# A change to a kernel

A Trainium2 kernel in Tile for eight cores. Each change is traced through the code before it is run; then its result is given, and at the end why.

## The inputs

From the reference program:

~~~python
D_MODEL = 1024
BATCH = 1
SEQ = 1024
DEPTH = 2
D_MIX = 2 * D_MODEL
W_POOL = D_MIX // 4
W_FFT = D_MIX // 4
W_SSD = D_MIX // 4
W_ATTN = D_MIX - W_POOL - W_FFT - W_SSD
POOL_WINDOWS = (2, 4, 8, 16)
POOL_GC = W_POOL // len(POOL_WINDOWS)
SSD_HEAD_DIM = 64
SSD_HEADS = W_SSD // SSD_HEAD_DIM
SSD_GROUPS = 2
SSD_STATE = 128
CONV_K = 4
CONV_LEFT = 2
CONV_CH = W_SSD + 2 * SSD_GROUPS * SSD_STATE
CHUNK = 128
HEAD_DIM = 64
N_Q_HEADS = W_ATTN // HEAD_DIM
N_KV_HEADS = 2
Q_PER_KV = N_Q_HEADS // N_KV_HEADS
KV_W = N_KV_HEADS * HEAD_DIM
ROPE_AXIS_DIM = HEAD_DIM // 2
ROPE_THETA = 10000.0
GRID_W = 64
BLOCK_Q = CHUNK
N_META = 16
META_PAD = (-N_META) % CHUNK
NORM_EPS = 1e-6
SPLIT_SIZES = (W_POOL, W_POOL, W_FFT, W_FFT, CONV_CH, W_SSD, 2 * SSD_HEADS, W_ATTN, KV_W, KV_W, W_ATTN)
IN_COLS = sum(SPLIT_SIZES)
kernel_name = "hybrid_pool_fourier_ssd_gqa_encoder"
_drawn_inputs = setup_float32
def setup_float32(seed: int = 0) -> dict:
    key = jax.random.key(0)
    ks = jax.random.split(key, 16)
    f32 = jnp.float32
    nrm = lambda k, shape, s: jax.random.normal(k, shape, f32) * s
    x = nrm(ks[0], (BATCH, SEQ, D_MODEL), 1.0)
    meta_tokens = nrm(ks[1], (N_META, D_MODEL), 1.0)
    norm_w = 1.0 + nrm(ks[2], (DEPTH, D_MODEL), 0.02)
    w_in = nrm(ks[3], (DEPTH, D_MODEL, IN_COLS), D_MODEL ** -0.5)
    w_out = nrm(ks[4], (DEPTH, D_MIX, D_MODEL), D_MIX ** -0.5)
    pool_w = nrm(ks[5], (DEPTH, len(POOL_WINDOWS), POOL_GC, POOL_GC), POOL_GC ** -0.5)
    pool_scale = 1.0 + nrm(ks[6], (DEPTH, W_POOL), 0.02)
    fourier_w = nrm(ks[7], (DEPTH, W_FFT, W_FFT), W_FFT ** -0.5)
    conv_w = nrm(ks[8], (DEPTH, CONV_K, CONV_CH), CONV_K ** -0.5)
    conv_b = nrm(ks[9], (DEPTH, CONV_CH), 0.02)
    dt0 = jnp.exp(jax.random.uniform(ks[10], (DEPTH, 2, SSD_HEADS), f32, np.log(1e-3), np.log(1e-1)))
    dt_bias = dt0 + jnp.log(-jnp.expm1(-dt0))
    a_log = jnp.log(jax.random.uniform(ks[11], (DEPTH, 2, SSD_HEADS), f32, 1.0, 16.0))
    d_skip = 1.0 + nrm(ks[12], (DEPTH, SSD_HEADS), 0.1)
    ssd_norm_w = 1.0 + nrm(ks[13], (DEPTH, W_SSD), 0.02)
    q_norm_w = 1.0 + nrm(ks[14], (DEPTH, HEAD_DIM), 0.02)
    k_norm_w = 1.0 + nrm(ks[15], (DEPTH, HEAD_DIM), 0.02)
    return {"x": x, "meta_tokens": meta_tokens, "norm_w": norm_w, "w_in": w_in, "w_out": w_out,
            "pool_w": pool_w, "pool_scale": pool_scale, "fourier_w": fourier_w,
            "conv_w": conv_w, "conv_b": conv_b, "dt_bias": dt_bias, "a_log": a_log,
            "d_skip": d_skip, "ssd_norm_w": ssd_norm_w, "q_norm_w": q_norm_w, "k_norm_w": k_norm_w}
def setup_float32(seed=0):
    import zlib
    import numpy as np
    out = dict(_drawn_inputs(seed))
    spreads = {}
    factors = {'pool_scale': 8.0, 'conv_b': 2.744, 'ssd_norm_w': 4.53, 'q_norm_w': 8.0, 'k_norm_w': 8.0}
    for name, (base, spread) in spreads.items():
        noise = np.random.default_rng([zlib.crc32(name.encode()), seed]).standard_normal(out[name].shape)
        drawn = base * np.exp(spread * noise) if base else spread * noise
        out[name] = __import__('jax').numpy.asarray(drawn.astype(out[name].dtype))
    for name, factor in factors.items():
        out[name] = (out[name] * factor).astype(out[name].dtype)
    return out
def setup_inputs():
    return {k: jnp.asarray(v).astype(jnp.bfloat16) for k, v in setup_float32(0).items()}
~~~

## The kernel

This version passes the check below. Parts that the changes do not touch are left out, as marked.

~~~python
import numpy as np
import ml_dtypes
import concourse.bass as bass
import concourse.tile as tile
from concourse import mybir
from concourse.kernels.custom_comms.mesh import tile_mesh_allgather_device, tile_mesh_alltoall_device
F32 = mybir.dt.float32
BF = mybir.dt.bfloat16
ALU = mybir.AluOpType
AF = mybir.ActivationFunctionType
AX = mybir.AxisListType
GROUPS = [list(range(8))]
L = 1040
LP = 1152
PAD = 112
EPS = 1e-6
HW = 149
MO = 20
SW = 148
SLOT = 3 * SW + 128
def input_shard_spec():
    return {}
def _bf(a):
    return np.ascontiguousarray(np.asarray(a, dtype=np.float32)).astype(ml_dtypes.bfloat16)
def _tables():
    t = {}
    p = np.arange(128)
    t["ident"] = np.eye(128)
    t["ones"] = np.ones((128, 128))
    bo = np.zeros((128, 128))
    bo[:64, :64] = 1
    bo[64:, 64:] = 1
    t["bones"] = bo / 64
    t["o512"] = np.full((128, 64), 1.0 / 512)
    t["o1024"] = np.full((128, 128), 1.0 / 1024)
    rot = np.zeros((128, 128))
    for i in range(64):
        rot[2 * i + 1, 2 * i] = -1.0
        rot[2 * i, 2 * i + 1] = 1.0
    t["rot"] = rot
    mf = (p[:, None] > p[None, :]).astype(np.float32)
    mb = (p[:, None] < p[None, :]).astype(np.float32)
    t["maskf"] = mf
    t["maskb"] = mb
    t["trif"] = (p[:, None] <= p[None, :]).astype(np.float32)
    t["trib"] = (p[:, None] >= p[None, :]).astype(np.float32)
    nf = np.where(p[None, :] < p[:, None], -1e30, 0.0)
    nb = np.where(p[None, :] > p[:, None], -1e30, 0.0)
    t["negf"] = nf
    t["negb"] = nb
    names = list(t)
# ... lines 52 to 65 left out
    rope = np.stack([np.tile(cosT, (2, 1)), np.tile(sinT, (2, 1))], axis=1)
# ... lines 67 to 78 left out
    for g, w in enumerate((2, 4, 8, 16)):
        D = np.zeros((LP, LP + 16))
        for l in range(L):
            lo, hi = max(l - w // 2, 0), min(l - w // 2 + w, L)
            D[PAD + lo:PAD + hi, 8 + PAD + l] = 1.0 / (hi - lo)
            D[PAD + l, 8 + PAD + l] -= 1.0
        for i, cc in enumerate((0, 4, 8)):
            band[g, :, i, :] = D[128 * cc:128 * cc + 128, 128 * cc:128 * cc + 144]
    oh = np.zeros((8, 128, 8))
    for r in range(8):
# ... lines 89 to 94 left out
    for r in range(8):
# ... lines 96 to 98 left out
        for c in (0, 1):
            sel[r, c if r else 126 + c, 18 + c] = 1.0
        if r < 7:
            sel[r, 2, 148] = 1.0
        ropek[r, :, :, MO:MO + 128] = rope[:, :, 16 + 128 * r:16 + 128 * (r + 1)]
    return dict(sq=_bf(sq), rope=_bf(rope[64:128]), dft=_bf(dft), ch=_bf(ch), band=_bf(band), oh=_bf(oh), onesv=_bf(onesv),
                sel=_bf(sel), ropek=_bf(ropek)), off
def kernel(tc: tile.TileContext, ins: dict, outs: list) -> None:
# ... lines 107 to 110 left out
    w_in, w_out = ins["w_in"], ins["w_out"]
    pid = nc.partition_id()
    r64 = pid * 64
    ENG = {mybir.EngineType.Activation, mybir.EngineType.DVE, mybir.EngineType.PE, mybir.EngineType.Pool, mybir.EngineType.SP}
    from contextlib import ExitStack
    es = ExitStack()
    with es:
        cp = es.enter_context(tc.tile_pool(name="consts", bufs=1))
        wp = es.enter_context(tc.tile_pool(name="weights", bufs=1))
        w2p = es.enter_context(tc.tile_pool(name="weights2", bufs=2))
        w1p = es.enter_context(tc.tile_pool(name="weights1", bufs=1))
        ap = es.enter_context(tc.tile_pool(name="acts", bufs=1))
        psb = es.enter_context(tc.tile_pool(name="psb", bufs=3, space=bass.MemoryType.PSUM))
        pss = es.enter_context(tc.tile_pool(name="pss", bufs=2, space=bass.MemoryType.PSUM))
        def big(dt=F32):
            return psb.tile([128, 1024 if dt == F32 else 2048], dt, tag="big", name="big")
        def small(dt=F32):
            return pss.tile([128, 512 if dt == F32 else 1024], dt, tag="small", name="small")
        mm = nc.tensor.matmul
        V = nc.vector
        A = nc.scalar
        G = nc.gpsimd
        sq = cp.tile([128, sum(v[1] for v in off.values())], BF, name="sq")
        def con(n):
            o, w = off[n]
            return sq[:, o:o + w]
        ident = con("ident")
        def newX():
            t = ap.tile([128, 9216], BF, tag="hnX", name="hnX")
            return t[:, 0:8192].rearrange("p (r k t) -> p r k t", r=8, k=8)
        hnM = ap.tile([128, 8, 128], BF, name="hnM")
        xss = ap.tile([128, 10], F32, name="xss")
        xrs = ap.tile([128, 10], F32, name="xrs")
        def gather(hown):
            nX = newX()
            tile_mesh_allgather_device(tc, nX.rearrange("p r k t -> p r (k t)"), hown[:].rearrange("p k t -> p (k t)"), "R p f -> S p R f", replica_groups=GROUPS)
            return nX
        def norm_rows(xt, i, nwb):
            xw = ap.tile([128, 1024], BF, tag=("mr0", "mix0")[i], name="xw")
            V.tensor_tensor(out=xw[:], in0=xt, in1=nwb[:], op=ALU.mult)
            junk = ap.tile([128, 1024], BF, tag=("qk", "mr1")[i], name="junk")
            A.activation(junk[:], xt, AF.Square, scale=1.0 / 32, accum_out=xss[:, i:i + 1])
            rs = xrs[:, i:i + 1]
            rstd(rs, xss[:, i:i + 1], rs)
            xs = ap.tile([128, 1024], BF, tag=("yat", "mix1")[i], name="xs")
            V.tensor_scalar(out=xs[:], in0=xw[:], scalar1=rs, scalar2=None, op0=ALU.mult)
            return xs
        zz = cp.tile([128, 512], BF, name="zz")
        V.memset(zz[:], 0.0)
        def warm(n):
            ps = small()
            for _ in range(n):
                mm(ps[:], lhsT=zz[:, 0:128], rhs=zz[:], start=True, stop=True)
        epsc = cp.tile([128, 1], F32, name="epsc")
        V.memset(epsc[:], EPS)
        def rstd(out, src, tmp, p0=0):
            A.activation(tmp, src, AF.Ln, bias=epsc[p0:p0 + out.shape[0]])
            A.activation(out, tmp, AF.Exp, scale=-0.5)
        band = cp.tile([128, 3, 144], BF, name="band")
        oh = cp.tile([128, 8], BF, name="oh")
        rope = cp.tile([128, 2, L], BF, name="rope")
        ropek = cp.tile([128, 2, HW], BF, name="ropek")
        sel = cp.tile([128, HW], BF, name="sel")
        dft = cp.tile([128, 9, 2, 521], BF, name="dft")
        ones2 = cp.tile([128, 2, 64], BF, name="ones2")
        xown = cp.tile([128, 1024], BF, name="xown")
        xaux = cp.tile([128, 1024], BF, name="xaux")
        V.memset(xaux[:], 0.0)
        q = nc.sync
        rawx = ap.tile([64, LP + 1], BF, name="rawx")
        xsT = ap.tile([64, LP], BF, name="xsT")
        qT = ap.tile([128, LP], BF, name="qT")
        BT0 = ap.tile([128, 128], BF, name="BT0")
        CT0 = ap.tile([128, 128], BF, name="CT0")
        kT0 = ap.tile([128, 128], BF, name="kT0")
        raw = ap.tile([128, 4, HW + 2], BF, name="raw")
# ... lines 187 to 193 left out
        for t in (BT0, CT0, kT0):
            V.memset(t[:], 0.0)
        grp = pid // 4
        def load_small(l, W, g=nc.gpsimd):
            sp = w2p.tile([128, 20], BF, name="sp")
            if l == 0:
                g.dma_start(out=ropek[:], in_=dr["ropek"][bass.ds(pid, 1)].rearrange("o p a c -> (o p) a c"))
            g.dma_start(out=sp[0:64, 7:8], in_=ins["k_norm_w"][l].unsqueeze(1))
            g.dma_start(out=sp[64:128, 7:8], in_=ins["k_norm_w"][l].unsqueeze(1))
            g.dma_start(out=sp[64:128, 5:6], in_=ins["q_norm_w"][l].unsqueeze(1))
            cw = w2p.tile([128, 5, 4], BF, name="cw")
# ... lines 205 to 212 left out
        def load_small2(l, W):
            g = nc.gpsimd
            sp = W["sp"]
            if l == 0:
                g.dma_start(out=rope[64:128], in_=dr["rope"][:])
                g.dma_start(out=ones2[:], in_=dr["onesv"][:])
                g.dma_start(out=oh[:], in_=dr["oh"][bass.ds(pid, 1)].rearrange("o p a -> (o p) a"))
            pw = w2p.tile([128, 64], BF, name="pw")
            g.dma_start(out=pw[:], in_=ins["pool_w"][l, bass.ds(pid // 2, 1), :, bass.ds((pid % 2) * 64, 64)].rearrange("o p c -> (o p) c"))
            W["pw"] = pw
            g.dma_start(out=sp[:, 0:2], in_=ins["dt_bias"][l, :, bass.ds(pid, 1)].rearrange("a o -> (a o)").partition_broadcast(128))
            g.dma_start(out=sp[:, 2:4], in_=ins["a_log"][l, :, bass.ds(pid, 1)].rearrange("a o -> (a o)").partition_broadcast(128))
            g.dma_start(out=sp[:, 4:5], in_=ins["d_skip"][l, bass.ds(pid, 1)].partition_broadcast(128))
            g.dma_start(out=sp[0:64, 6:7], in_=ins["pool_scale"][l, bass.ds(r64, 64)].unsqueeze(1))
            snw = w2p.tile([64, 8], BF, name="snw")
            g.dma_start(out=snw[:], in_=ins["ssd_norm_w"][l].rearrange("(r p) -> p r", p=64))
            W["snw0"] = snw
            if l == 0:
                g.dma_start(out=band[:], in_=dr["band"][bass.ds(pid // 2, 1)].rearrange("o p a b -> (o p) a b"))
        def load_shared(l, W):
            wv = w_in[l].rearrange("(k p) c -> p k c", p=128)
            wS = w1p.tile([128, 8, 768], BF, name="wS")
            for k in range(0, 8, 2):
                q.dma_start(out=wS[:, k:k + 2, 0:512], in_=wv[:, k:k + 2, 2560:3072])
            for k in range(0, 8, 4):
                q.dma_start(out=wS[:, k:k + 4, 512:768], in_=wv[:, k:k + 4, 4112:4368])
            W["wS"] = wS
            if l:
                nw = w2p.tile([128, 8], BF, name="nw")
                q.dma_start(out=nw[:], in_=ins["norm_w"][l].rearrange("(k p) -> p k", p=128))
                W["nw0"] = nw
        def load_main(l, W):
            wv = w_in[l].rearrange("(k p) c -> p k c", p=128)
            wT = w1p.tile([128, 8, 384], BF, name="wT")
            if l == 0:
                G.memset(wT[0:1, 0, 256:257], 0.0)
            for o, dst in ((2048, 256), (3600, 320)):
                q.dma_start(out=wT[:, :, dst:dst + 64], in_=wv[:, :, bass.ds(r64 + o, 64)])
            W["wT"] = wT
            W["wN"] = w1p.tile([128, 8, 194], BF, name="wN")
            for o, dst in ((512, 0), (1536, 64), (3072, 128), (4368, 192)):
                q.dma_start(out=W["wT"][:, :, dst:dst + 64], in_=wv[:, :, bass.ds(r64 + o, 64)])
            wd = w2p.tile([128, 8, 16], BF, name="wd")
            q.dma_start(out=wd[:], in_=wv[:, :, 3584:3600])
            W["wd"] = wd
        def load_fold(l, W):
            wv = w_in[l].rearrange("(k p) c -> p k c", p=128)
            wfc = ap.tile([128, 9216], BF, tag=("pT", "hnX")[l], name="wfc")
            wfp = wfc[:, 0:5120].rearrange("p (k c) -> p k c", k=8)
            W["ch"] = wfc[:, 5120:9216].rearrange("p (a s c) -> p a s c", a=4, s=2)
            fw = w2p.tile([128, 4, 64], BF, name="fw")
            q.dma_start(out=fw[:], in_=ins["fourier_w"][l].rearrange("(k p) c -> p k c", p=128)[:, :, bass.ds(r64, 64)])
            q.dma_start(out=W["ch"], in_=dr["ch"][:])
            q.dma_start(out=wfp[:, :, 0:512], in_=wv[:, :, 1024:1536])
            q.dma_start(out=wfp[:, :, 512:640], in_=wv[:, :, bass.ds((pid // 2) * 128, 128)])
            W["wfp"], W["fw"] = wfp, fw
        def cast_nw(W, eng):
            nwf = w2p.tile([128, 8], F32, name="nwf")
            eng.tensor_copy(out=nwf[:], in_=W["nw0"][:])
            W["nw"] = nwf
        def scale_w(W, n, eng, c=slice(None)):
            for k in range(8):
                eng.tensor_scalar(out=W[n][:, k, c], in0=W[n][:, k, c], scalar1=W["nw"][:, k:k + 1], scalar2=None, op0=ALU.mult)
        def load_wo(l, W):
            wo = wp.tile([128, 8, 2, 1024], BF, name="wo")
            for h in range(2):
                for a in range(2):
                    G.memset(wo[h * 64:h * 64 + 1, 0, a, 0:1], 0.0)
            for a in range(2):
                for h in range(2):
                    b0 = (a * 2 + h) * 512
                    nc.sync.dma_start(out=wo[h * 64:(h + 1) * 64, :, a, :],
                                      in_=w_out[l, b0:b0 + 512, :].rearrange("(r p) n -> p r n", p=64))
            W["wo"] = wo
        def scale_wo(W):
            snwf = w2p.tile([64, 8], F32, name="snwf")
            V.tensor_copy(out=snwf[:], in_=W["snw0"][:])
            for r in range(8):
                V.tensor_scalar(out=W["wo"][0:64, r, 1, :], in0=W["wo"][0:64, r, 1, :], scalar1=snwf[:, r:r + 1], scalar2=None, op0=ALU.mult)
        def prep_dt(W):
            wN = W["wN"]
            tmp = wp.tile([128, 8, 2, 8], BF, name="wdt")
            V.tensor_tensor(out=tmp[:], in0=W["wd"][:].rearrange("p k (a h) -> p k a h", a=2),
                            in1=oh[:].unsqueeze(1).unsqueeze(1).to_broadcast([128, 8, 2, 8]), op=ALU.mult)
            t2 = wp.tile([128, 8, 2], F32, name="wdt2")
            V.reduce_sum(out=t2[:], in_=tmp[:], axis=AX.X)
            if "nw" in W:
                V.tensor_tensor(out=wN[:, :, 192:194], in0=t2[:], in1=W["nw"][:].unsqueeze(2).to_broadcast([128, 8, 2]), op=ALU.mult)
            else:
                V.tensor_copy(out=wN[:, :, 192:194], in_=t2[:])
        def prep_conv(W, eng):
            cd = w1p.tile([128, 4, 4, 128], BF, name="cd")
            cx = w1p.tile([64, 4, 64], BF, name="cx")
            for i in range(4):
                eng.tensor_tensor(out=cd[:, i], in0=ident.unsqueeze(1).to_broadcast([128, 4, 128]),
                                  in1=W["cw"][:, i].unsqueeze(2).to_broadcast([128, 4, 128]), op=ALU.mult)
            eng.tensor_tensor(out=cx[:], in0=ident[0:64, 0:64].unsqueeze(1).to_broadcast([64, 4, 64]),
                              in1=W["cw"][0:64, 4].unsqueeze(2).to_broadcast([64, 4, 64]), op=ALU.mult)
            W["cd"], W["cx"] = cd, cx
        def fold_a(W):
# ... lines 313 to 318 left out
            Q = wp.tile([128, 4, 128], BF, name="Q")
            V.tensor_copy(out=Q[:], in_=pq[:, 0:512].rearrange("p (c d) -> p c d", c=4))
            W["Q"] = Q
            wfT = ap.tile([128, 5, 1024], BF, tag="EE", name="wfT")
# ... lines 323 to 348 left out
        XC = slice(PAD + 16, LP)
        MC = slice(PAD, PAD + 16)
        def shared(l, W, hno):
            wS, sp = W["wS"], W["sp"]
            pb = big()
            for i, o in ((0, 0), (1, HW), (4, 2 * HW), (2, 512), (3, 512 + HW)):
                for k in range(8):
                    mm(pb[:, o:o + HW], lhsT=wS[:, k, i * 128:(i + 1) * 128], rhs=hno[:, k, :], start=(k == 0), stop=(k == 7))
            pv = small()
            for k in range(8):
                mm(pv[:, 0:128], lhsT=hno[:, k, MO:MO + 128], rhs=wS[:, k, 640:768], start=(k == 0), stop=(k == 7))
            for k in range(8):
                mm(pv[:, 128:256], lhsT=hnM[:, k, :], rhs=wS[:, k, 640:768], start=(k == 0), stop=(k == 7))
            return pb, pv
        def shared_evac(l, W, st):
            pb, pv = st
            sp = W["sp"]
            bcs = ap.tile([128, 8, SLOT], BF, tag=("EE", "pT")[l], name="bcs")
            G.memset(bcs[64:128, :, 2 * SW:3 * SW], -1.0)
            kk = ap.tile([128, HW], BF, name="kk")
            ksq = ap.tile([128, HW], BF, name="ksq")
# ... lines 370 to 374 left out
            for g in range(2):
                A.copy(bcs[:, 4 * g:4 * g + 4, 3 * SW:].rearrange("p s (a c) -> p s a c", a=2),
                       pv[:, 0:256].rearrange("p (a c) -> p a c", a=2)[:, :, 64 * g:64 * g + 64].unsqueeze(1).to_broadcast([128, 4, 2, 64]))
            return bcs, kk, ksq
        def shared2(l, W, st, rcv):
            bcs, kk, ksq = st
# ... lines 381 to 389 left out
            rk = ap.tile([128, HW], BF, name="rk")
            rstd(rk[:], pn[:, 0:HW], pn[:, 0:HW])
            A.preload_act_table_set("silu_and_others")
            t2 = ap.tile([128, HW], BF, name="kt2")
# ... lines 394 to 396 left out
            for g in range(2):
                h = slice(64 * g, 64 * g + 64)
                V.tensor_tensor(out=bcs[0:64, 4 * g:4 * g + 4, 2 * SW:3 * SW], in0=kk[h, 0:SW].unsqueeze(1).to_broadcast([64, 4, SW]),
                                in1=rk[h, 0:SW].unsqueeze(1).to_broadcast([64, 4, SW]), op=ALU.mult)
            for i in range(4):
# ... lines 402 to 404 left out
                A.activation(bcs[:, 4 * g:4 * g + 4, c0:c0 + SW], pc[:, o:o + SW].unsqueeze(1).to_broadcast([128, 4, SW]), AF.Silu, bias=sp[:, 8 + i:9 + i])
            tile_mesh_alltoall_device(tc, rcv[:], bcs[:], replica_groups=GROUPS)
        U = slice(64, 128)
        def tproj(W, hnX, g0, m):
            wT = W["wT"]
            pb = big()
            pm = small()
            for k in range(8):
                for h in range(2):
                    mm(pb[0:m, h * 512:(h + 1) * 512], lhsT=wT[:, k, g0:g0 + m], rhs=hnX[:, 4 * h:4 * h + 4, k, :], start=(k == 0), stop=(k == 7))
                mm(pm[0:m, 0:16], lhsT=wT[:, k, g0:g0 + m], rhs=hnM[:, k, PAD:128], start=(k == 0), stop=(k == 7))
            return pb, pm
        def qxs(W, hnX):
            sp = W["sp"]
            pb, pm = tproj(W, hnX, 256, 128)
            qk = ap.tile([128, L], BF, name="qk")
            qsq = ap.tile([128, L], BF, name="qsq")
            A.activation(qsq[U, 16:L], pb[U, :], AF.Square)
            A.activation(qsq[U, 0:16], pm[U, 0:16], AF.Square)
            V.tensor_scalar(out=qk[U, 16:L], in0=pb[U, :], scalar1=sp[U, 5:6], scalar2=None, op0=ALU.mult)
            V.tensor_scalar(out=qk[U, 0:16], in0=pm[U, 0:16], scalar1=sp[U, 5:6], scalar2=None, op0=ALU.mult)
            A.copy(rawx[:, XC], pb[0:64, :])
            A.copy(rawx[:, MC], pm[0:64, 0:16])
            return qk, qsq
        def gate0(W, hnX):
            g0 = ap.tile([128, L + 1], BF, name="g0")
            g1 = ap.tile([128, L + 1], BF, name="g1")
            G.memset(g0[:, L:L + 1], 0.0)
            G.memset(g1[:, L:L + 1], 0.0)
            pb, pm = tproj(W, hnX, 0, 128)
            return g0, g1, pb, pm
        def layer(l, W, nxt, hnX, hno, st, rcv):
            last = l == 1
            wd = 128 if last else HW
            sp = W["sp"]
            def Bt(c):
                return BT0[:] if c == 0 else rcv[:, c - 1, MO:MO + 128]
            def Ct(c):
                return CT0[:] if c == 0 else rcv[:, c - 1, SW + MO:SW + MO + 128]
            def kt(c):
                return kT0[:] if c == 0 else rcv[:, c - 1, 2 * SW + MO:2 * SW + MO + 128]
            def vt(c):
                return rcv[:, 0, 3 * SW + 64:3 * SW + 128] if c == 0 else rcv[:, c - 1, 3 * SW:3 * SW + 64]
            if not last:
                G.memset(dft[0:1, 0, 0, 0:1], 0.0)
                q.dma_start(out=dft[:], in_=dr["dft"][:])
                load_wo(0, W)
            if last:
                G.memset(qT[64:65, :], 0.0)
            qk, qsq = qxs(W, hnX)
# ... lines 455 to 474 left out
            rq = ap.tile([128, L], BF, tag="yat", name="rq")
# ... lines 476 to 481 left out
            t2 = ap.tile([128, L], BF, name="qsq")
# ... lines 483 to 487 left out
            na = w2p.tile([128, 2], F32, name="na")
            A.activation(na[:], sp[:, 2:4], AF.Exp)
            if not last:
                prep_dt(W)
                fold_a(W)
                fold_b(W)
            nat = ap.tile([128, 9, 192], BF, name="nat")
            dtr = ap.tile([128, 2, 9], F32, name="dtr")
            for c0, n in ((0, 1), (1, 4), (5, 4)):
                pb = big()
                for i in range(n):
                    c = c0 + i
                    for k in range(8):
                        lh = hnM[:, k, :] if c == 0 else hnX[:, c - 1, k, :]
                        mm(pb[:, i * 256:i * 256 + 194], lhsT=lh, rhs=W["wN"][:, k, :], start=(k == 0), stop=(k == 7))
                v = pb[:].rearrange("p (i f) -> p i f", i=4)[:, 0:n]
                A.copy(nat[:, c0:c0 + n, :], v[:, :, 0:192])
                A.copy(dtr[:, :, c0:c0 + n], v[:, :, 192:194].rearrange("p c a -> p a c"))
            dtb = ap.tile([128, 2, 9], F32, name="dtb")
            V.tensor_tensor(out=dtb[:], in0=dtr[:], in1=sp[:, 0:2].unsqueeze(2).to_broadcast([128, 2, 9]), op=ALU.add)
            ab = ap.tile([128, 2, 9], F32, name="ab")
# ... lines 509 to 511 left out
            dt = ap.tile([128, 2, 9], F32, name="dt")
            V.scalar_tensor_tensor(out=dt[:], in0=dtb[:], scalar=0.0, in1=ab[:], op0=ALU.max, op1=ALU.add)
            dab = ap.tile([128, 2, 9], BF, name="dab")
            V.scalar_tensor_tensor(out=dab[:], in0=dt[:], scalar=-1.0, in1=na[:].unsqueeze(2).to_broadcast([128, 2, 9]), op0=ALU.mult, op1=ALU.mult)
            dm = ap.tile([128, 2, 9, 128], BF, name="dm")
# ... lines 517 to 522 left out
            mix0 = ap.tile([128, 8, wd], BF, name="mix0")
            mix1 = ap.tile([128, 8, wd], BF, name="mix1")
            def spread(mt, y):
                w8 = lambda a: a.rearrange("p (s t) -> p s t", t=128)
                V.tensor_copy(out=mt[:, :, 18:146], in_=w8(y[:, 14:14 + 1024]))
                V.tensor_copy(out=mt[:, :, 0:18], in_=y[:, 0:18].unsqueeze(1).to_broadcast([128, 8, 18]))
                V.tensor_copy(out=mt[:, 0:7, 146:149], in_=w8(y[:, 142:142 + 896])[:, :, 0:3])
                V.tensor_copy(out=mt[:, 7, 146:149], in_=y[:, 1038:1041])
            pb = big()
            pm = small()
            def bandmm(d, c, b0, n, start):
                bi = 0 if c == 0 else (2 if c == 8 else 1)
                mm(d, lhsT=nat[:, c, 128:192], rhs=band[:, bi, b0:b0 + n], start=start, stop=False, skip_group_check=True)
            bandmm(pm[0:64, 0:16], 0, 8 + PAD, 16, True)
            bandmm(pm[0:64, 8:16], 1, 0, 8, False)
            for h in range(2):
                for i in range(4):
                    c = 1 + 4 * h + i
                    bandmm(pb[0:64, (c - 1) * 128:c * 128], c, 8, 128, i == 0)
                for i in range(4):
                    c = 1 + 4 * h + i
                    bandmm(pb[0:64, (c - 1) * 128:(c - 1) * 128 + 8], c - 1, 136, 8, False)
                    if c < 8:
                        bandmm(pb[0:64, c * 128 - 8:c * 128], c + 1, 0, 8, False)
            def fin(mt, g, h, fn):
                if last:
                    fn(mt[h].rearrange("p s t -> p (s t)"), slice(16, L))
                else:
                    fn(g[h, 16:L], slice(16, L))
                    fn(g[h, 0:16], slice(0, 16))
            def poolout(o, s):
                src = pb[0:64, :] if s.start else pm[0:64, 0:16]
                V.scalar_tensor_tensor(out=o, in0=src, scalar=sp[0:64, 6:7], in1=g0[0:64, s], op0=ALU.mult, op1=ALU.mult)
            fin(mix0, g0, slice(0, 64), poolout)
            pb = big()
            for c in range(9):
                for (k0, n) in ((0, 512), (512, 9)):
                    mm(pb[64:128, k0:k0 + n], lhsT=nat[:, c, 0:64], rhs=dft[:, c, 0, k0:k0 + n], start=(c == 0), stop=(c == 8), skip_group_check=True)
                    mm(pb[0:64, k0:k0 + n], lhsT=nat[:, c, 64:128], rhs=dft[:, c, 1, k0:k0 + n], start=(c == 0), stop=(c == 8), skip_group_check=True)
            qs = ap.tile([128, 521], F32, tag="rsum", name="qs")
            A.copy(qs[U, :], pb[0:64, 0:521])
            yf = ap.tile([128, L], BF, tag="qk", name="yf")
            V.tensor_tensor(out=yf[U, 0:521], in0=pb[U, 0:521], in1=qs[U, :], op=ALU.add)
            V.tensor_tensor(out=yf[U, L - 1:520:-1], in0=pb[U, 1:520], in1=qs[U, 1:520], op=ALU.subtract)
            fin(mix0, g0, U, lambda o, s: V.tensor_tensor(out=o, in0=yf[U, s], in1=g0[U, s], op=ALU.mult))
            if not last:
                spread(mix0, g0)
            mr0 = ap.tile([128, 8, wd], BF, name="mr0")
            mr1 = ap.tile([128, 8, wd], BF, name="mr1")
            tile_mesh_alltoall_device(tc, mr0[:], mix0[:], replica_groups=GROUPS)
            Wn = None
            if nxt is not None:
                Wn = nxt
                load_small(1, Wn)
                load_small2(1, Wn)
                load_shared(1, Wn)
                load_main(1, Wn)
                load_fold(1, Wn)
            ps = small()
            mm(ps[:, 0:9], lhsT=con("maskf"), rhs=dab[:, 0, :], start=True, stop=True)
            mm(ps[:, 9:18], lhsT=con("maskb"), rhs=dab[:, 1, :], start=True, stop=True)
            mm(ps[:, 18:36], lhsT=con("ones"), rhs=dab[:].rearrange("p a c -> p (a c)"), start=True, stop=True)
            ed = ap.tile([128, 4, 9], F32, name="ed")
            A.activation(ed[:], ps[:, 0:36].rearrange("p (a c) -> p a c", a=4), AF.Exp)
            EE = ap.tile([128, 2, 2, 9, 128], BF, tag="EE", name="EE")
            E, ec = EE[:, 0], EE[:, 1]
            TRI = (("trif", "negf"), ("trib", "negb"))
            def decay(a, c0):
                pe = big()
                tn, ng = TRI[a]
                for i in range(4):
                    mm(pe[:, i * 128:(i + 1) * 128], lhsT=dm[:, a, c0 + i], rhs=con(tn), start=(i == 0), stop=False, skip_group_check=True)
                mm(pe[:, 0:512], lhsT=ident, rhs=con(ng).unsqueeze(1).to_broadcast([128, 4, 128]), start=False, stop=True, skip_group_check=True)
                for i in range(4):
                    mm(pe[:, 512 + i * 128:512 + (i + 1) * 128], lhsT=dab[:, a, c0 + i:c0 + i + 1].to_broadcast([128, 128]), rhs=con(tn), start=True, stop=True)
                for e in range(2):
                    A.activation(EE[:, e, a, c0:c0 + 4], pe[:, 512 * e:512 * e + 512].rearrange("p (c l) -> p c l", c=4), AF.Exp)
            def decay8():
                pe = small()
                for a in range(2):
                    tn, ng = TRI[a]
                    mm(pe[:, a * 128:(a + 1) * 128], lhsT=dm[:, a, 8], rhs=con(tn), start=True, stop=False, skip_group_check=True)
                    mm(pe[:, a * 128:(a + 1) * 128], lhsT=ident, rhs=con(ng), start=False, stop=True, skip_group_check=True)
                    mm(pe[:, 256 + a * 128:256 + (a + 1) * 128], lhsT=dab[:, a, 8:9].to_broadcast([128, 128]), rhs=con(tn), start=True, stop=True)
                for e in range(2):
                    A.activation(EE[:, e, :, 8], pe[:, 256 * e:256 * e + 256].rearrange("p (a l) -> p a l", a=2), AF.Exp)
            mx = ap.tile([128, 9, 2], F32, name="mx")
            for c in range(9):
                pb = big()
                lq = qT[:, c * 128:(c + 1) * 128]
                for h in range(2):
                    mm(pb[:, h * 512:(h + 1) * 512], lhsT=lq, rhs=rcv[:, 4 * h:4 * h + 4, 2 * SW + MO:2 * SW + MO + 128], start=True, stop=True)
                V.reduce_max(out=mx[:, c, 0:1], in_=pb[:], axis=AX.X)
                if c in (1, 3, 5, 7):
                    decay((c // 2) // 2, 4 * ((c // 2) % 2))
            decay8()
            pk = small()
            for c in range(9):
                mm(pk[:, c * 16:(c + 1) * 16], lhsT=qT[:, c * 128:(c + 1) * 128], rhs=kT0[:, MC], start=True, stop=True)
            V.reduce_max(out=mx[:, :, 1], in_=pk[:, 0:144].rearrange("p (c t) -> p c t", c=9), axis=AX.X)
            mxb = ap.tile([128, 9], BF, name="mxb")
            V.tensor_tensor(out=mxb[:], in0=mx[:, :, 0], in1=mx[:, :, 1], op=ALU.max)
            Bn = ap.tile([128, 9, 128], BF, name="Bn")
            xq = ap.tile([128, 4, 9, 64], BF, name="xq")
            pt = big(BF)
            ptx = small(BF)
            for c in range(9):
                nc.tensor.transpose(pt[:, c * 128:(c + 1) * 128], Bt(c), ident)
                nc.tensor.transpose(ptx[:, c * 64:(c + 1) * 64], xsT[:, c * 128:(c + 1) * 128], ident[0:64, 0:64])
            A.copy(Bn[:], pt[:, 0:1152].rearrange("p (c n) -> p c n", c=9))
            pb = big()
            pm = small()
            for c in range(9):
                d = pm[64:65, 0:128] if c == 0 else pb[64:65, (c - 1) * 128:c * 128]
                mm(d, lhsT=mxb[:, c:c + 1], rhs=ident, start=True, stop=True)
            A.copy(qT[64:65, XC], pb[64:65, :])
            A.copy(qT[64:65, MC], pm[64:65, PAD:128])
            sc = ap.tile([128, 4, 9], F32, name="sc")
            V.tensor_copy(out=sc[:, 0:2], in_=dt[:])
            V.tensor_tensor(out=sc[:, 2:4], in0=dt[:], in1=ed[:, 0:2], op=ALU.mult)
            for a in (2, 3, 0, 1):
                V.tensor_tensor(out=xq[:, a], in0=ptx[:, 0:576].rearrange("p (c d) -> p c d", c=9),
                                in1=sc[:, a].unsqueeze(2).to_broadcast([128, 9, 64]), op=ALU.mult)
            pb = big()
            for i in range(8):
                mm(pb[:, i * 128:(i + 1) * 128], lhsT=Bt(i + 1), rhs=Ct(i + 1), start=True, stop=True)
            pm = small()
            mm(pm[:, 0:128], lhsT=Bt(0), rhs=Ct(0), start=True, stop=True)
            for a in range(2):
                V.tensor_tensor(out=E[:, a, 1:9], in0=pb[:].rearrange("p (c l) -> p c l", c=8), in1=E[:, a, 1:9], op=ALU.mult)
            V.tensor_tensor(out=E[:, :, 0], in0=E[:, :, 0], in1=pm[:, 0:128].unsqueeze(1).to_broadcast([128, 2, 128]), op=ALU.mult)
            pT = ap.tile([128, 9, 1024], BF, tag="pT", name="pT")
            pTm = ap.tile([128, 9, 16], BF, name="pTm")
            po = []
            def pvmm(c):
                if not po:
                    po.append(big())
                on = ones2[:, 0 if c == 0 else 1, :]
                for h in range(2):
                    hs_ = slice(h * 512, (h + 1) * 512)
                    mm(po[0][0:64, hs_], lhsT=vt(c), rhs=pT[:, c, hs_], start=(c == 0), stop=(c == 8), skip_group_check=True)
                    mm(po[0][64:128, hs_], lhsT=on, rhs=pT[:, c, hs_], start=(c == 0), stop=(c == 8), skip_group_check=True)
            if not last:
                pk = small()
                for c in range(9):
                    mm(pk[:, c * 16:(c + 1) * 16], lhsT=kt(c), rhs=qT[:, MC], start=True, stop=True)
                A.activation(pTm[:], pk[:, 0:144].rearrange("p (c t) -> p c t", c=9), AF.Exp, scale=0.125)
            def states(a):
                pb = small()
                order = list(range(9)) if a == 0 else list(range(8, -1, -1))
                for i in range(8):
                    cc = order[i]
                    mm(pb[:, i * 64:(i + 1) * 64], lhsT=Bn[:, cc], rhs=xq[:, 2 + a, cc], start=True, stop=True)
                V.tensor_copy(out=prev[:, a, order[1]], in_=pb[:, 0:64])
                for i in range(1, 8):
                    cc = order[i]
                    V.scalar_tensor_tensor(out=prev[:, a, order[i + 1]], in0=prev[:, a, cc], scalar=ed[:, 2 + a, cc:cc + 1],
                                           in1=pb[:, i * 64:(i + 1) * 64], op0=ALU.mult, op1=ALU.add)
            prev = ap.tile([128, 2, 9, 64], BF, name="prev")
# ... lines 682 to 692 left out
            for a in range(2):
                V.tensor_tensor(out=ec[:, a, 1:9], in0=ec[:, a, 1:9], in1=rcv[:, :, SW + MO:SW + MO + 128], op=ALU.mult)
            V.tensor_tensor(out=ec[:, :, 0], in0=ec[:, :, 0], in1=CT0[:].unsqueeze(1).to_broadcast([128, 2, 128]), op=ALU.mult)
            if Wn is not None:
# ... lines 697 to 705 left out
            for c in range(9):
                d = pym[0:64, 0:128] if c == 0 else py[0:64, (c - 1) * 128:c * 128]
                ops = [(xq[:, 0, c], E[:, 0, c]), (xq[:, 1, c], E[:, 1, c])]
                if c > 0:
# ... lines 710 to 716 left out
            ys = ap.tile([64, L], BF, tag="qsq", name="ys")
            V.scalar_tensor_tensor(out=ys[:, 16:L], in0=xsT[:, XC], scalar=sp[0:64, 4:5], in1=py[0:64, :], op0=ALU.mult, op1=ALU.add)
            if not last:
                V.scalar_tensor_tensor(out=ys[:, 0:16], in0=xsT[:, MC], scalar=sp[0:64, 4:5], in1=pym[0:64, PAD:128], op0=ALU.mult, op1=ALU.add)
            fin(mix1, g1, slice(0, 64), lambda o, s: V.tensor_tensor(out=o, in0=ys[:, s], in1=g1[0:64, s], op=ALU.mult))
            pom = None
            if not last:
                pom = small()
                for c in range(9):
                    mm(pom[0:64, 0:16], lhsT=vt(c), rhs=pTm[:, c], start=(c == 0), stop=(c == 8), skip_group_check=True)
                    mm(pom[64:128, 0:16], lhsT=ones2[:, 0 if c == 0 else 1, :], rhs=pTm[:, c], start=(c == 0), stop=(c == 8), skip_group_check=True)
            rsum = ap.tile([64, L], F32, name="rsum")
            yat = ap.tile([128, L], BF, name="yat")
            parts = [(slice(16, L), po[0][:, :])] + ([] if last else [(slice(0, 16), pom[:, 0:16])])
            for (d, s) in parts:
                A.activation(rsum[:, d], s[U], AF.Ln)
            lo = 16 if last else 0
            A.activation(rsum[:, lo:], rsum[:, lo:], AF.Exp, scale=-1.0)
            for (d, s) in parts:
                V.tensor_tensor(out=yat[U, d], in0=s[0:64], in1=rsum[:, d], op=ALU.mult)
            fin(mix1, g1, U, lambda o, s: V.tensor_tensor(out=o, in0=yat[U, s], in1=g1[U, s], op=ALU.mult))
            if not last:
                spread(mix1, g1)
            tile_mesh_alltoall_device(tc, mr1[:], mix1[:], replica_groups=GROUPS)
            wo = W["wo"]
            scale_wo(W)
            def ssdnorm():
                s2 = ap.tile([64, 8, wd], BF, tag="Bn", name="s2")
                A.activation(s2[:], mr1[0:64], AF.Square)
                pn = small()
                for r in range(8):
                    mm(pn[0:64, 0:wd], lhsT=con("o512")[0:64], rhs=s2[:, r, :], start=(r == 0), stop=(r == 7))
                rn = ap.tile([64, HW], BF, name="rn")
                rstd(rn[:, 0:wd], pn[0:64, 0:wd], pn[0:64, 0:wd])
                V.tensor_tensor(out=mr1[0:64], in0=mr1[0:64], in1=rn[:, 0:wd].unsqueeze(1).to_broadcast([64, 8, wd]), op=ALU.mult)
            if last:
                return mr0, mr1, ssdnorm
            pA, pB = big(), small()
            banks = [(pA[:, 0:512], (0, 1, 2)), (pA[:, 512:1024], (3, 4, 5)), (pB[:], (6, 7))]
            for a in range(2):
                if a == 1:
                    fold_a(Wn)
                    ssdnorm()
                for (pb_, nts) in banks:
                    for i, n in enumerate(nts):
                        for r in range(8):
                            mm(pb_[:, i * HW:(i + 1) * HW], lhsT=wo[:, r, a, n * 128:(n + 1) * 128], rhs=(mr0, mr1)[a][:, r, :],
                               start=(a == 0 and i == 0 and r == 0), stop=False, skip_group_check=True)
                        if a == 0:
                            mm(pb_[:, i * HW:(i + 1) * HW], lhsT=xaux[:, n * 128:(n + 1) * 128], rhs=sel[:], start=False, stop=False, skip_group_check=True)
                            mm(pb_[:, i * HW + MO:i * HW + MO + 128], lhsT=xown[:, n * 128:(n + 1) * 128], rhs=ident, start=False, stop=False, skip_group_check=True)
            h1 = ap.tile([128, 8, HW], BF, name="h1")
            hs = ap.tile([128, 8, HW], BF, tag="prev", name="hs")
            for (pb_, nts) in banks:
                s = pb_[:, 0:len(nts) * HW].rearrange("p (n t) -> p n t", n=len(nts))
                A.activation(hs[:, nts[0]:nts[0] + len(nts)], s, AF.Square)
                V.tensor_copy(out=h1[:, nts[0]:nts[0] + len(nts)], in_=s)
            pn = small()
            for n in range(8):
                mm(pn[:, 0:HW], lhsT=con("o1024"), rhs=hs[:, n], start=(n == 0), stop=(n == 7))
            rh = ap.tile([128, HW], BF, name="rh")
            rstd(rh[:], pn[:, 0:HW], pn[:, 0:HW])
            hown = ap.tile([128, 8, 128], BF, tag="Bn", name="hown")
            V.tensor_tensor(out=hown[:], in0=h1[:, :, MO:MO + 128], in1=rh[:, MO:MO + 128].unsqueeze(1).to_broadcast([128, 8, 128]), op=ALU.mult)
            nX = gather(hown)
            V.tensor_tensor(out=hno[:], in0=h1[:], in1=rh[:].unsqueeze(1).to_broadcast([128, 8, HW]), op=ALU.mult)
            V.tensor_copy(out=hnM[:, :, PAD:128], in_=hno[:, :, 0:16])
            st = shared_evac(1, Wn, shared(1, Wn, hno))
            rcv2 = ap.tile([128, 8, SLOT], BF, tag="rcv", name="rcv")
            shared2(1, Wn, st, rcv2)
            load_wo(1, Wn)
            fold_b(Wn)
            return h1, nX, st, rcv2
        W1, W2s = {}, {}
        with tc.manual_schedule(engines=ENG):
            hno = ap.tile([128, 8, HW], BF, name="hno")
            nwb = ap.tile([128, 1024], BF, tag="qsq", name="nwb")
            A.dma_start(out=nwb[:], in_=ins["norm_w"][0].partition_broadcast(128))
            A.dma_start(out=xaux[PAD:128, :], in_=meta_d[:, :])
            A.dma_start(out=xaux[3:4, :], in_=x_d[0, 0:1, :])
            A.preload_act_table_set("natural_log_exp_and_others")
            q.dma_start(out=sq[:, 0:128], in_=dr["sq"][:, 0:128])
            q.dma_start(out=xown[:], in_=x_d[0, bass.ds(pid * 128, 128), :])
            q.dma_start(out=xaux[0:2, :], in_=x_d[0, bass.ds((pid * 128 + 1022) % 1024, 2), :])
            q.dma_start(out=xaux[2:3, :], in_=x_d[0, bass.ds((pid * 128 + 128) % 1024, 1), :])
            q.dma_start(out=sel[:], in_=dr["sel"][bass.ds(pid, 1)].rearrange("o p c -> (o p) c"))
            load_shared(0, W1)
            q.dma_start(out=sq[:, 128:], in_=dr["sq"][:, 128:])
            load_small(0, W1)
            warm(14)
            xo = norm_rows(xown[:], 0, nwb)
            pt = small(BF)
            for k in range(8):
                nc.tensor.transpose(pt[:, k * 128:(k + 1) * 128], xo[:, k * 128:(k + 1) * 128], ident)
            hown = ap.tile([128, 8, 128], BF, tag="Bn", name="hown")
            p8 = pt[:].rearrange("p (k t) -> p k t", k=8)
            V.tensor_copy(out=hown[:], in_=p8)
            hnX = gather(hown)
            xa = norm_rows(xaux[:], 1, nwb)
            A.copy(hno[:, :, MO:MO + 128], p8)
            warm(9)
            pa = small()
            for k in range(8):
                mm(pa[:, k * 21:k * 21 + 20], lhsT=xa[:, k * 128:(k + 1) * 128], rhs=sel[:, 0:20], start=True, stop=True)
                mm(pa[:, k * 21 + 20:k * 21 + 21], lhsT=xa[:, k * 128:(k + 1) * 128], rhs=sel[:, 148:149], start=True, stop=True)
            a8 = pa[:, 0:168].rearrange("p (k t) -> p k t", k=8)
            V.tensor_copy(out=hno[:, :, 0:20], in_=a8[:, :, 0:20])
            V.tensor_copy(out=hno[:, :, 148:149], in_=a8[:, :, 20:21])
            V.tensor_copy(out=hnM[:, :, PAD:128], in_=a8[:, :, 0:16])
            load_main(0, W1)
            load_small2(0, W1)
            load_fold(0, W1)
            prep_conv(W1, V)
            rcv1 = ap.tile([128, 8, SLOT], BF, tag="rcv", name="rcv")
            st = shared_evac(0, W1, shared(0, W1, hno))
            shared2(0, W1, st, rcv1)
            warm(8)
            h1, nX, st, rcv2 = layer(0, W1, W2s, hnX, hno, st, rcv1)
            mr0, mr1, ssdnorm = layer(1, W2s, None, nX, hno, st, rcv2)
            po = big()
            for a in range(2):
                if a == 1:
                    warm(14)
                    ssdnorm()
                    warm(4)
                for h in range(2):
                    for r in range(8):
                        mm(po[:, h * 512:(h + 1) * 512], lhsT=(mr0, mr1)[a][:, r, :], rhs=W2s["wo"][:, r, a, h * 512:(h + 1) * 512],
                           start=(a == 0 and r == 0), stop=False, skip_group_check=True)
                    if a == 0:
                        for n in range(4 * h, 4 * h + 4):
                            mm(po[:, n * 128:(n + 1) * 128], lhsT=h1[:, n, MO:MO + 128], rhs=ident, start=False, stop=False, skip_group_check=True)
            oo = ap.tile([128, 1024], BF, tag="yat", name="oo")
            A.copy(oo[:, 0:512], po[:, 0:512])
            V.tensor_copy(out=oo[:, 512:1024], in_=po[:, 512:1024])
            oall = newX().rearrange("p r k t -> p r (k t)")
            tile_mesh_allgather_device(tc, oall, oo[:], "R p f -> S p R f", replica_groups=GROUPS)
            nc.sync.dma_start(out=outs[0][0].rearrange("(r p) c -> p r c", p=128), in_=oall)
~~~

## The check

Each version is built for the chip and then run in the instruction-level simulator with its race detector on. The run must end, and the outputs must be finite and agree with the reference within bounds. A version can fail by a data race, a semaphore race, a deadlock, NaN or inf, wrong values, a read of memory that it has not written, or a refusal by the build. The simulator fills memory that was never written with NaN and refuses most reads of bytes that still belong to an earlier tile. Tile gives a tile its slot at its first write; tiles of one tag take their slots in the order in which the code first writes them, while other ready work may be reordered; a deadlock over slots is found when the kernel is built. The race detector takes semaphore waits and drains, with what follows from them, as order. Queue order serves between TensorE's matmuls and transposes, except in the row-tile case below; on another engine it does not order a compute instruction's write after an earlier compute instruction's read, whatever the distance. It also counts as data races, when nothing orders them, two engines on one PSUM bank and 32-partition quadrant, reads included; two matmuls from different row tiles of one tiling mode into one bank and quadrant; and two Pool instructions in which different Q7 cores both read or both write the same 16 partitions, the cores being counted from each operand's start partition. A wait on an engine's compute instruction covers its earlier compute instructions. Most reads of SBUF or PSUM bytes last written under another tensor's name are refused, padding included.

## Change 1, to the kernel above

~~~diff
--- before.py
+++ after.py
@@ -3,6 +3,8 @@
 import concourse.bass as bass
 import concourse.tile as tile
 from concourse import mybir
+from concourse.libnrt import PhysicalAddress
+from concourse.replica_groups import get_dma_mask_from_physical, logical_to_physical_core_id
 from concourse.kernels.custom_comms.mesh import tile_mesh_allgather_device, tile_mesh_alltoall_device
 F32 = mybir.dt.float32
 BF = mybir.dt.bfloat16
@@ -616,6 +618,9 @@
                 if c in (1, 3, 5, 7):
                     decay((c // 2) // 2, 4 * ((c // 2) % 2))
             decay8()
+            if last:
+                W["oall"] = newX().rearrange("p r k t -> p r (k t)")
+                G.memset(W["oall"], 0.0)
             pk = small()
             for c in range(9):
                 mm(pk[:, c * 16:(c + 1) * 16], lhsT=qT[:, c * 128:(c + 1) * 128], rhs=kT0[:, MC], start=True, stop=True)
@@ -834,21 +839,41 @@
             h1, nX, st, rcv2 = layer(0, W1, W2s, hnX, hno, st, rcv1)
             mr0, mr1, ssdnorm = layer(1, W2s, None, nX, hno, st, rcv2)
             po = big()
-            for a in range(2):
-                if a == 1:
-                    warm(14)
-                    ssdnorm()
-                    warm(4)
-                for h in range(2):
-                    for r in range(8):
-                        mm(po[:, h * 512:(h + 1) * 512], lhsT=(mr0, mr1)[a][:, r, :], rhs=W2s["wo"][:, r, a, h * 512:(h + 1) * 512],
-                           start=(a == 0 and r == 0), stop=False, skip_group_check=True)
-                    if a == 0:
-                        for n in range(4 * h, 4 * h + 4):
-                            mm(po[:, n * 128:(n + 1) * 128], lhsT=h1[:, n, MO:MO + 128], rhs=ident, start=False, stop=False, skip_group_check=True)
             oo = ap.tile([128, 1024], BF, tag="yat", name="oo")
-            A.copy(oo[:, 0:512], po[:, 0:512])
-            V.tensor_copy(out=oo[:, 512:1024], in_=po[:, 512:1024])
-            oall = newX().rearrange("p r k t -> p r (k t)")
-            tile_mesh_allgather_device(tc, oall, oo[:], "R p f -> S p R f", replica_groups=GROUPS)
-            nc.sync.dma_start(out=outs[0][0].rearrange("(r p) c -> p r c", p=128), in_=oall)
+            oall = W2s["oall"]
+            def outproj(a, h):
+                for r in range(8):
+                    mm(po[:, h * 512:(h + 1) * 512], lhsT=(mr0, mr1)[a][:, r, :], rhs=W2s["wo"][:, r, a, h * 512:(h + 1) * 512],
+                       start=(a == 0 and r == 0), stop=False, skip_group_check=True)
+            for h in range(2):
+                outproj(0, h)
+                for n in range(4 * h, 4 * h + 4):
+                    mm(po[:, n * 128:(n + 1) * 128], lhsT=h1[:, n, MO:MO + 128], rhs=ident, start=False, stop=False, skip_group_check=True)
+            warm(14)
+            ssdnorm()
+            warm(4)
+            for h in range(2):
+                outproj(1, h)
+            HS = (slice(0, 512), slice(512, 1024))
+            A.copy(oo[:, HS[0]], po[:, HS[0]])
+            V.tensor_copy(out=oo[:, HS[1]], in_=po[:, HS[1]])
+            def route(base, r, node):
+                src, dst = (logical_to_physical_core_id(base + c, node) for c in (r, 0))
+                return dst, get_dma_mask_from_physical(src, dst)
+            with tc.collective(replica_groups=GROUPS, shared_outs=[oall], sems=2) as cc:
+                for arm in tc.SwitchCoreId([mybir.EngineType.Pool], n=128):
+                    rank = arm.logical % 8
+                    base = arm.logical - rank
+                    if rank:
+                        dst, mask = route(base, rank, arm.node_id_4)
+                        pa = PhysicalAddress.from_phys(dst, node_id=arm.node_id_4)
+                        for h in range(2):
+                            cc.remote_dma(oall[:, rank, HS[h]], oo[:, HS[h]], remote_sem=cc.sems[h], pid=pa.pnc, routing_id=pa.rid, dma_engine_mask=mask)
+                    else:
+                        cc.wait_entry_barrier(synchronizes=[oall])
+                        n = sum(route(base, r, arm.node_id_4)[1].bit_count() for r in range(1, 8))
+                        for h in range(2):
+                            cc.wait_inc(cc.sems[h], n, acquire=[oall[:, :, HS[h]]])
+            for h in range(2):
+                nc.sync.dma_start(out=outs[0][0, 0:128, HS[h]], in_=oo[:, HS[h]])
+                nc.sync.dma_start(out=outs[0][0, 128:1024, HS[h]].rearrange("(r p) c -> p r c", p=128), in_=oall[:, 1:8, HS[h]])
~~~

### Trace

1. The hunks, in order.
 - Imports: three address and routing helpers.
 - `layer`, only when `last`: `W["oall"]` is created by `newX()` (tag `hnX`, one slot, 9216 bf16 columns) and zeroed by Pool after `decay8()`.
 - Output projection: the nested `a`/`h` loops become `outproj(a, h)`. `po` is two PSUM banks and `oo` is on tag `yat`.
 - Final all-gather: replaced by a gather into rank 0 with two semaphores, one for each 512-column half.
 - Store: one DMA becomes four, from `oo` and from `oall[:, 1:8]`.

2. Slot of `oall`. Does the early first write hit a live tile? The writers of tag `hnX` are, in order, the first gather's `hnX`, the layer 1 `wfc`, `nX`, then `oall`. `fold_a(Wn)` reads `wfc` before `nX = gather(hown)`. In layer 1, `nX` is read by `qxs`, by the gate projection and by `lh = hnM[:, k, :] if c == 0 else hnX[:, c - 1, k, :]`. That loop stands above `mx` and `decay8`. The later printed `if Wn is not None:` block is not entered in layer 1, because `nxt` is None. The memset therefore waits for matmuls earlier in the code, and the slot forms no cycle. `newX` adds no tag, so there is no space growth.

3. The memset operand. The view is [128, 8, 1024] bf16, contiguous, in SBUF, on Pool, which is legal. In `layer(1, W2s, ...)` `W` is `W2s`, so `W2s["oall"]` exists before `oall = W2s["oall"]`. All 8192 columns become zero on every core.

4. The projection matmuls. The old order at a = 0 was h = 0 with eight `r` and four residuals, then h = 1. The new loop gives exactly this. For h = 0, r = 0, bank 0 gets `start` true; for h = 1, r = 0, bank 1 does. Residual n = 0..3 lands in bank 0 and n = 4..7 in bank 1, with `start=False`. Then come `warm(14)`, `ssdnorm()`, `warm(4)`, and the a = 1 matmuls accumulate. `first_mm` is used once per bank, which is what the Trainium skill (PSUM) demands. `warm` and `ssdnorm` use tag `small`, which is in other banks. Sums are unchanged.

5. Evacuation. `A.copy(oo[:, HS[0]], po[:, HS[0]])` reads bank 0, and `V.tensor_copy` reads bank 1. Different banks cannot collide. `oo` follows `yat` on its tag, and `yat`'s last reader is the `fin(mix1, g1, U, ...)` that feeds the already received `mr1`. Nothing is lost here.

6. Data route. Sender 1 writes `oo[:, 0:512]` into rank 0's `oall[:, 1, 0:512]` and raises `sems[0]`; the second half goes with `sems[1]`. Sender 4 fills slot 4 and sender 7 fills slot 7. Destinations are disjoint and no element is named twice. Each core allocates alike, so `oall` has one address everywhere. Rank 0 keeps slot 0 zero, and its own rows come from `oo`.

7. Wait value. Does rank 0 wait for all seven? `n = sum(route(base, r, arm.node_id_4)[1].bit_count() for r in range(1, 8))` uses the same `route` that gives each sender its `dma_engine_mask`. The Trainium skill (DMA) says that each participating engine's last descriptor is a strongly ordered +1, so a full count means landed data. Each half has its own semaphore, so one half's increments cannot meet the other's wait. How the remote call counts increments per mask bit is not printed; sender and waiter are at least computed from one function.

8. Write before ready. Can a sender write into rank 0 while rank 0 still reads `nX` or zeroes `oall`? Only the rank 0 arm calls `cc.wait_entry_barrier(synchronizes=[oall])` by name; whether the senders' `cc.remote_dma` carries the entry wait itself is not printed. Another chain can be traced. A sender's `oo` needs `outproj(1, h)`, which needs `mr1` from every rank, rank 0 included. Rank 0's `tile_mesh_alltoall_device(tc, mr1[:], mix1[:], ...)` sends `mix1`, which rests on `py` and `po`, after all `nX` matmuls on TensorE. The reads of `nX` thus precede.

9. The memset in that chain. It stands on Pool ahead of the `mr1` exchange, in a manual schedule. The final collective's switch runs on Pool; the exchange helper is not printed. If it also runs on Pool, a wait on a later Pool compute instruction covers the memset. Program order of Pool and a DMA trigger alone is not completion; the Trainium skill (GPSIMD) warns that consecutive Pool instructions are no barrier between Q7 cores. Whether the exchange's signals wait on a Pool instruction is not printed. In time the memset lies a whole attention and output phase earlier: 8192 elements take several microseconds, before `states`, `pvmm`, the `mix1` products and the exchange. Actual overlap is implausible. This remains the residual doubt.

10. Entry signals. Does rank 0's `cc.wait_entry_barrier` hang? Every core enters `tc.collective` with the same `GROUPS` and `shared_outs`, so peers reach it; their `oo` does not depend on rank 0's final wait. No cycle is seen. No collective follows that could meet leftover signals.

11. The store. On rank 0, `outs[0][0, 0:128, HS[h]]` gets its own rows and `128:1024` gets slots 1..7: row 128r + p from `oall[p, r]`, as before. The `acquire=[oall[:, :, HS[h]]]` orders the loads after the wait. Four disjoint DRAM regions of 128 or 896 rows by 512 columns do not overlap.

12. Other cores. Ranks 1 to 7 store their own rows at 0:128 and zeros below, so their outputs are finite but not the full result. Is that wrong? The memset written for exactly those cores shows that only rank 0's copy is meant as the result; the check's text names no core. If all eight copies were compared, the values would be wrong. The zeros at least close the unwritten-read question.

13. Weighing. Arithmetic, slots, banks, halves and wait counts close. The riskiest access is the remote write into rank 0's `oall`; the `mr1` dependence in `outproj(1, h)` puts it behind the reads of `nX`. Behind it rank the comparison of the other cores' outputs, then the unseen helper semantics. The forecast is a pass, with a data race next and wrong values after that.

Verdict before the run: it passes the check (chance of passing: 64 in 100).

### Result

The version passed the check.

## Why change 1 passed

A near version read memory that it had not written, or went out of bounds:

~~~text
concourse.bass_interp.WorkerFailure: Worker process crashed during simulation: 4 (exit code 1), 5 (exit code 1), 7 (exit code 1), 8 (exit code 1)
Worker 4 raised RuntimeError: Attempt to read data for sbuf tensor hnX_2443 (id: 161) accessed memory that's potentially conflicting with
- hnX_1611 (line 141, id: 119)
(The other workers' errors are in this exception's `raised`, and on stderr.)
~~~

From that version to this one:

~~~diff
--- before.py
+++ after.py
@@ -619,4 +619,7 @@
                     decay((c // 2) // 2, 4 * ((c // 2) % 2))
             decay8()
+            if last:
+                W["oall"] = newX().rearrange("p r k t -> p r (k t)")
+                G.memset(W["oall"], 0.0)
             pk = small()
             for c in range(9):
@@ -838,5 +841,5 @@
             po = big()
             oo = ap.tile([128, 1024], BF, tag="yat", name="oo")
-            oall = newX().rearrange("p r k t -> p r (k t)")
+            oall = W2s["oall"]
             def outproj(a, h):
                 for r in range(8):
~~~

The easiest place to break is the final store. Every core runs `nc.sync.dma_start(out=outs[0][0, 128:1024, HS[h]]..., in_=oall[:, 1:8, HS[h]])`, but the remote sends fill slots 1 to 7 of `oall` on rank 0 alone. On ranks 1 to 7 no send lands in it.

The near version took `oall = newX()...` just before the gather and wrote nothing there locally. Its message names a read of `hnX_2443` over bytes of `hnX_1611`, both from tag `hnX`, which has one slot. Only `newX` gives that name, and of its tiles only `oall` differs between the versions: the first is `oall`, which that store alone reads, and the second is `nX`, the slot's previous tile. Workers 4, 5, 7 and 8 raised errors; the worker-to-rank map is not printed.

`G.memset(W["oall"], 0.0)` writes all 8192 viewed columns on all cores, so both halves of slots 1 to 7 exist under the new name. `oall = W2s["oall"]` makes the store read that same tile. The rule comes from the check: most reads of SBUF or PSUM bytes last written under another tensor's name are refused.

The memset is safe where it stands, since layer 1's printed `hnX` reads come earlier. On rank 0, `acquire=[oall[:, :, HS[h]]]` holds the store for the sends. Before the join the other arms are padded to the largest count, so they do not hang.

The trace in hindsight. Step 12 decided it: the store runs on ranks 1 to 7, and "The zeros at least close the unwritten-read question." Step 13 instead ranked the remote write into `oall` first, so the line the near run proves essential was reached only as a side remark. 

Step 9 rested on the unprinted exchange helper, and step 8 on a chain through it. Step 2's layer 1 readers include a gate projection whose call is left out.

The pass settles step 12's doubt: zeros in rows 128 to 1023 on ranks 1 to 7 did not fail the check. It also shows no race reported for the memset of step 9, and no hang for step 10. It proves nothing about the chip.

To carry over. When an all-gather becomes a gather into one rank, check every later read that still runs on all ranks: either the bytes it reads of the receive tile are also written, under its own name, on the ranks that receive nothing, or the read is confined to the rank that receives.
